# A change to a kernel

A Trainium2 kernel in raw Bass. Each change is traced through the code before it is run; then its result is given, and at the end why.

## The inputs

From the reference program:

~~~python
D_MODEL = 1024
BATCH = 1
SEQ = 512
DEPTH = 1
EPS = 1e-6
HG_HEADS = 8
HG_DK = 128
HG_DV = D_MODEL // HG_HEADS
HG_KW = HG_HEADS * HG_DK
HG_VW = HG_HEADS * HG_DV
HG_CHUNK = 32
CONV_WIDTH = D_MODEL
CONV_K = 31
IN_SIZES = (HG_KW, HG_KW, HG_VW, HG_VW, CONV_WIDTH, CONV_WIDTH, D_MODEL, D_MODEL)
IN_SPLITS = tuple(int(s) for s in np.cumsum(IN_SIZES)[:-1])
N_IN = sum(IN_SIZES)
PEER_HEADS = 8
PEER_NKEYS = 128
PEER_EXPERTS = PEER_NKEYS * PEER_NKEYS
PEER_DQ = 256
PEER_TOPK = 16
PEER_BLOCK = 128
DEPTH_2 = 2
N_MIXERS = 3
HEAD_DIM = 64
BLOCK = 128
D_FF = 4 * D_MODEL
A_HEADS = D_MODEL // HEAD_DIM
A_GROUPS = ((128, 1, 6), (512, 4, 5), (2048, 16, 5))
B_HEADS = D_MODEL // (2 * HEAD_DIM)
C_HEADS = D_MODEL // HEAD_DIM
C_KV_HEADS = 4
C_GROUP = C_HEADS // C_KV_HEADS
GRID_W = 64
ROPE_THETA = 10000.0
AXIS_ROPE_DIM = HEAD_DIM // 2
NUM_BUCKETS = 32
REL_MAX_DISTANCE = 1024
REL_BIAS_HEADS = A_HEADS
_drawn_inputs = setup_inputs
def setup_inputs(seed=0):
    out = dict(first_inputs(seed))
    for name, value in second_inputs(seed + 1).items():
        if name != "x":
            out[name + "_2"] = value
    return out
def setup_inputs(seed=0):
    import zlib
    import numpy as np
    out = dict(_drawn_inputs(seed))
    spreads = {}
    factors = {'ada_b': 2.876,
     'norm1_g': 6.731,
     'hg_norm_g': 8.0,
     'conv_b': 7.927,
     'conv_ln_g': 8.0,
     'conv_ln_b': 8.0,
     'norm2_g': 6.133,
     'norm_mix_g_2': 4.848,
     'norm_final_g_2': 8.237,
     'b_lambda_2': 4.903,
     'b_subln_g_2': 46.441,
     'norm_mlp_g_2': 3.424}
    for name, (base, spread) in spreads.items():
        noise = np.random.default_rng([zlib.crc32(name.encode()), seed]).standard_normal(out[name].shape)
        drawn = base * np.exp(spread * noise) if base else spread * noise
        out[name] = jnp.asarray(drawn.astype(out[name].dtype))
    for name, factor in factors.items():
        out[name] = (out[name] * factor).astype(out[name].dtype)
    return out
~~~

## The kernel

This version passes the check below. Parts that the changes do not touch are left out, as marked.

~~~python
import itertools
from contextlib import ExitStack, contextmanager
import numpy as np
import concourse.bass as bass
from concourse import mybir
from concourse.alu_op_type import AluOpType as ALU
P = 128
T = 512
D = 1024
KT = D // P
TT = T // P
EPS = 1e-6
HEADS = 8
CONV_K = 31
LEVELS = (64, 32, 16, 8, 4, 2, 1)
PEER_HEADS, NKEYS, TOPK = 8, 128, 16
SLOTS = PEER_HEADS * TOPK
A_HEADS = 16
A_GROUPS = ((128, 1, 6), (512, 4, 5), (2048, 16, 5))
B_HEADS = 8
GROUPS = 16
# ... lines 22 to 28 stand in the diff
LOWEST = -3.0e38
STRIP = T + (TT - 1) * P
RING = 4
BANKS = 4
Q_ADA1, Q_HEADS, Q_GATES, Q_WA, Q_WB, Q_WOUT, Q_WQ, Q_PEER = 0, 2, 6, 10, 11, 12, 13, 15
Q_QKV_A, Q_WO_A, Q_MLP_A = 47, 50, 51
Q_QKV_B, Q_WO_B, Q_MLP_B, Q_END = 59, 62, 63, 71
N_SPLIT = 8 * (Q_END - Q_HEADS)
# ... lines 37 to 50 left out
class Steps:
    def __init__(self, eng, sem):
        self.eng, self.sem, self.count, self.regs = eng, sem, 0, []
# ... lines 54 to 58 left out
    def mark(self, ins):
        ins.then_inc(self.sem, 1)
        self.count += 1
    def wait(self):
        self.eng.wait_ge(self.sem, self.value())
    def done(self, ins):
        self.mark(ins)
        self.wait()
# ... lines 67 to 73 left out
        at = self.count
# ... lines 75 to 80 left out
def build(nc, panels, xT, cols, consts, lmask, keysT, oh, rel, blam, ada_rest, u_rows, v_rows, outT, gdram, adram, btab, strips_dram):
    F32 = mybir.dt.float32
    U32 = mybir.dt.uint32
    ACT = mybir.ActivationFunctionType
    AX = mybir.AxisListType
    v_, s_, g_, t_ = nc.vector, nc.scalar, nc.gpsimd, nc.tensor
    ctx = ExitStack()
    with ctx:
# ... lines 89 to 91 left out
        def both(name, shape):
            with nc.sbuf_tensor(name, shape, F32) as t:
                pass
            return t, ctx.enter_context(nc.sbuf_tensor(name + "_r", shape, F32R))
        def sem(name):
            return ctx.enter_context(nc.semaphore(name))
        ps = ctx.enter_context(nc.psum_tensor("ps", [P, 8, 512], F32))
# ... lines 99 to 109 left out
        with nc.sbuf_tensor("arena", [P, 27520], F32) as arena:
# ... lines 111 to 120 left out
        ident, iota = cst[:, 0:P], cst[:, P:2 * P]
        def view(at, *shape):
            n = int(np.prod(shape))
            a = arena[:, at:at + n]
            if len(shape) == 1:
                return a
            names = "abcd"[:len(shape)]
            return a.rearrange("p (" + " ".join(names) + ") -> p " + " ".join(names),
                               **{names[k]: shape[k] for k in range(1, len(shape))})
        og, cv, sga, sgb = (view(4096 * n, KT, T) for n in range(4))
        og_r, cv_r, sga_r = parts[:3]
        at = 4096
# ... lines 133 to 164 left out
        qpeer = view(0, 16, T)
        gbuf = [view(16384, NKEYS, 64), view(8192, NKEYS, 64)]
        ky = view(8192, 16, P)
        srep = view(26624, P)
# ... lines 169 to 186 stand in the diff
        piu = sb("piu", [P, 2, SLOTS], U32)
        pif = piu[:].rearrange("p a b -> p (a b)").bitcast(F32).rearrange("p (a b) -> p a b", a=2)
        slot = sb("slot", [P, 3, SLOTS])
        slotT = sb("slotT", [P, 3, P])
# ... lines 191 to 194 left out
        act_in = view(16384, 4, DENSE)
        gi = view(17920, 2, 2 * DENSE_TILES, 512)
# ... lines 197 to 219 left out
        w_slot = [sem(f"w_slot{i}") for i in range(RING)]
        hi_ready, lo_ready = sem("hi_ready"), sem("lo_ready")
        gemm_done = sem("gemm_done")
        bank_free = [sem(f"bank_free{i}") for i in range(BANKS)]
# ... lines 224 to 227 left out
        dve_step, ones_set = sem("dve_step"), sem("ones_set")
# ... lines 229 to 242 left out
            "cv_ready", "mean_done", "xc_ready", "cvn_ready", "cvs_ready"))
        m_ready, lnsq_ready, upre = sem("m_ready"), sem("lnsq_ready"), sem("upre")
        x_high, warm, summed = sem("x_high"), sem("warm"), sem("summed")
        sc_done, sc_sb, ky_in = sem("sc_done"), sem("sc_sb"), sem("ky_in")
# ... lines 247 to 253 stand in the diff
        rows_in = [sem(f"rows_in{i}") for i in range(U_BUFS)]
        u_done, v_done = sem("u_done"), sem("v_done")
        gate_ps, gated_ps, hid_high = sem("gate_ps"), sem("gated_ps"), sem("hid_high")
        a_in = [sem(f"a_in{i}") for i in range(4)]
        vt_done, vt_sb = sem("vt_done"), sem("vt_sb")
        v_copied, v_turned = sem("v_copied"), sem("v_turned")
        g_in = [sem(f"g_in{i}") for i in range(2)]
# ... lines 261 to 263 left out
        for s in range(2):
            att.append({n: sem(f"{n}_{s}") for n in (
# ... lines 266 to 269 left out
        b_high, b_out = sem("b_high"), sem("b_out")
        bsq_ready = sem("bsq_ready")
        out_done, carried = sem("out_done"), sem("carried")
        def hot_at(n):
# ... lines 274 to 290 stand in the diff
            return cc[:, COLS[name] + k:COLS[name] + k + 1]
        @block.sync
        def _(sp):
            for j in range(RING):
                sp.dma_start(ring[:, j], panels[j]).then_inc(w_slot[j], 16)
# ... lines 296 to 314 stand in the diff
            sp.wait_ge(out_done, 64)
        @block.tensor
        def _(pe):
            not_split = [8 * Q_HEADS]
            def start_panel(q8, j, split, unit=8):
                if unit == 4:
                    pe.wait_ge(lo_ready, q8 * 4 + (j + 1 - not_split[0]))
                    pe.wait_ge(bank_free[j], q8 * 1 + 0)
# ... lines 323 to 325 left out
                else:
                    pe.wait_ge(w_slot[j % RING], q8 * 32 + 16 * (j // RING + 1))
                if not (isinstance(q8, int) and q8 * 2 + j // BANKS == 0):
                    pe.wait_ge(bank_free[j % BANKS], q8 * 2 + j // BANKS)
            def panel(q8, j, x, n=T, unit=8, ready=None, ks=range(KT)):
# ... lines 331 to 345 left out
                if ks[-1] == KT - 1:
                    last.then_inc(gemm_done, 1)
            def two_panels(q8, x, ready):
# ... lines 349 to 351 left out
                for k in range(KT):
                    pe.wait_ge(ready[0], ready[1] + k + 1)
                    for j in range(2):
# ... lines 355 to 357 left out
                        ins = t_.matmul(out, ring_r[:, j, k, :], xh[:, k, :], start=False, stop=(k == KT - 1))
                        if k == KT - 1:
                            ins.then_inc(gemm_done, 1)
# ... lines 361 to 393 left out
            for s in range(2):
                pe.wait_ge(gemm_done, 8 * s + 8)
# ... lines 396 to 478 left out
            def conv_mean(k):
                pe.wait_ge(cv_ready, k + 1)
                ins = t_.matmul(ps[:, 6, :], ones[:], cv[:, k, :], start=(k == 0), stop=(k == KT - 1))
# ... lines 482 to 540 left out
            for o in range(1, 4):
                first = 2 * Q_PEER + (FIRST + (HOT + BETWEEN) * (o - 1)) // 4
# ... lines 543 to 557 left out
            def up(q, r=None):
# ... lines 559 to 562 left out
            def down(s, q, par, g):
# ... lines 564 to 594 left out
            def attention(s, r, q_qkv, q_wo):
# ... lines 596 to 638 left out
                def weighted(n, par, hh, u, kt):
# ... lines 640 to 644 left out
                    ins = t_.matmul(ps[:, 6 + (hh if s == 0 else 0), :], vtok[:, kt, n * P:(n + 1) * P] if s else vs[:, par, kt, :],
# ... lines 646 to 727 left out
        def _(act):
# ... lines 729 to 734 left out
            def high(q8, j):
                if isinstance(q8, int) and 8 * q8 + j >= 8 * Q_END:
                    return
                act.wait_ge(w_slot[j % RING], q8 * 32 + 16 * (j // RING + 1))
                s_.activation(high_w[:, j % RING], ring[:, j % RING], ACT.Copy).then_inc(hi_ready, 1)
# ... lines 740 to 785 left out
            def high_x(r):
# ... lines 787 to 789 left out
                for k in range(KT):
                    act.wait_ge(upre, n + k + 1)
                    if r < 2:
                        ins = s_.activation(uT_r[:, k, :], sq[:, k, :], ACT.Identity, bias=ada[:, 24 * r + k:24 * r + k + 1])
                    else:
                        ins = s_.activation(uT_r[:, k, :], sq[:, k, :], ACT.Copy)
# ... lines 796 to 835 left out
            def head(h, hh, q8, ahead, before=True, last=False):
# ... lines 837 to 850 left out
                s_.activation(vb[:, hh], ps[:, 2, :].rearrange("p (a b) -> p a b", a=TT), ACT.Copy).then_inc(bank_free[2], 1)
# ... lines 852 to 903 left out
            def gates_pair(i):
                q8 = i + Q_GATES
                for par in range(2):
                    j0 = 4 * par
                    taken(q8, j0)
                    act.wait_ge(bank_free[1], q8 * 2 + par)
                    s_.activation(sg[:, 1, :], ps[:, 0, :], ACT.Sigmoid).then_inc(bank_free[0], 1)
# ... lines 911 to 920 left out
                    for j, dst in ((2, sga), (3, sgb)):
                        taken(q8, j0 + j)
                        to = dst[:, 2 * i + par:2 * i + par + 1, :] if isinstance(i, int) else dst[:, bass.ds(i * 2 + par, 1), :]
                        s_.activation(to, ps[:, j:j + 1, :], ACT.Sigmoid).then_inc(bank_free[j], 1)
# ... lines 925 to 960 left out
            def score_copy(hp):
                act.wait_ge(sc_done, hp + 1)
                s_.activation(qpeer[:, hp, :], ps[:, 4 + hp % 4, :], ACT.Copy).then_inc(sc_sb, 1)
            for j in range(16):
                taken(Q_WQ, j)
                s_.activation(qpeer[:, j, :], ps[:, j % BANKS, :], ACT.Copy).then_inc(bank_free[j % BANKS], 1)
                high(Q_WQ, j + 3)
                if j >= 2:
# ... lines 969 to 976 stand in the diff
                high(Q_PEER + n // 8, n % 8 + 3)
                act.wait_ge(bank_free[j], 2 * Q_PEER + n // 4 + 1)
                act.dma_start(adram[n:n + 1].rearrange("n p t -> p n t"), to.unsqueeze(1)).then_inc(a_out[j], 16)
            def gate_exps(o):
                act.wait_ge(gate_in, o + 1)
                s_.activation(slot[:, 2, :], slot[:, 2, :], ACT.Exp).then_inc(gate_exp, 1)
            def gates_out(o, n):
                half, t0 = n // 16, 4 * (n % 16)
                if n == 16 and o == 1:
# ... lines 986 to 1006 stand in the diff
                    act.wait_ge(g_in[g % 2], 16 * (g // 2 + 1))
                if m >= 2:
                    act.wait_ge(hid_ready[0], m - 1)
                s_.activation(ps[:, chain_bank(m), 0:DENSE].rearrange("p (a t) -> p a t", t=64), gi[:, g % 2, :, 64 * k:64 * k + 64],
                              ACT.Copy).then_inc(gate_ps, 1)
            def hid_top(m):
                act.wait_ge(gated_ps, m + 1)
                s_.activation(hid[1 - m // 8 % 2][0][:, m % 8, 0:DENSE], ps[:, chain_bank(m), 0:DENSE], ACT.Copy).then_inc(hid_high, 1)
# ... lines 1015 to 1058 stand in the diff
                hid_top(m)
                if m + 4 < 8 * GROUPS:
                    fetch(m + 4)
                if s % 8 == 0 and s // 8 + 2 < GROUPS:
                    act.wait_ge(gate_ps, s + 8)
                    gates(s // 8 + 2)
                if m + 2 < 8 * GROUPS:
                    gate_copy(m + 2)
                taken(q + s // 8, s % 8)
                high(q + s // 8, s % 8 + 3)
                if s == 110:
                    act.wait_ge(v_done, SLOTS)
                    s_.activation(ysb, ps[:, 5:7, :].rearrange("p a b -> p (a b)"), ACT.Copy).then_inc(ysb_ready, 1)
            last_before(2, Q_PEER + 31)
            def up(s, q, g, par, first=False):
                for j in range(8):
# ... lines 1075 to 1079 left out
                    s_.activation(gel[:, j % 4, :], ps[:, j % BANKS, :], ACT.Relu).then_inc(bank_free[j % BANKS], 1)
                    high(q, j + 3)
            def down(q):
# ... lines 1083 to 1096 left out
            def attention(s, r, q_qkv):
# ... lines 1098 to 1171 left out
                for b in range(BANKS):
                    act.wait_ge(bank_free[b], 2 * (q_qkv + 3))
# ... lines 1174 to 1216 left out
        def _(ve):
# ... lines 1218 to 1329 left out
            for n in range(16):
# ... lines 1331 to 1333 left out
                if k == 0:
                    ins = v_.tensor_scalar(ada_front[:, s, :], rows, small[:, 0:1], None, ALU.mult)
                else:
                    ve.wait_ge(gemm_done, n)
                    ins = v_.scalar_tensor_tensor(out=ada_front[:, s, :], in0=rows, scalar=small[:, k:k + 1], in1=ada_front[:, s, :],
# ... lines 1339 to 1374 left out
            def ada_add(h, hh, n):
                ve.wait_ge(ada_in[n % 2], h * 32 + 16 * (n // 2 + 1))
                k = 4 * hh + n
                for half in range(2):
                    part = ada_in_buf[n % 2][:, 0, T * half:T * half + T]
                    if k == 0:
                        ins = v_.tensor_scalar(ada_sum[half], part, small[:, 0:1], None, ALU.mult)
                    else:
                        if half == 0:
                            ve.wait_ge(ada_used, h * 4 + n)
                        ins = v_.scalar_tensor_tensor(out=ada_sum[half], in0=part, scalar=small[:, k:k + 1], in1=ada_sum[half],
                                                      op0=ALU.mult, op1=ALU.add)
                ins.then_inc(ada_used, 1)
            def head(h, hh, q8, before=True, sets=None):
# ... lines 1389 to 1395 left out
                for n in range(TT):
                    ins = v_.tensor_tensor_scan(out=bb[:, n * P:(n + 1) * P], data0=ones[:], data1=lf[:, n * P:(n + 1) * P],
# ... lines 1398 to 1400 left out
                def differences(n):
                    l, r, m = seg(bb, LEVELS[n])
                    dl, dr, _ = seg(db[:, n % 2, :], LEVELS[n])
# ... lines 1404 to 1432 left out
                for n in range(7):
# ... lines 1434 to 1438 left out
                    dl, dr, _ = seg(db[:, n % 2, :], LEVELS[n])
                    ql, qr, _ = seg(q, LEVELS[n])
                    kl, kr, _ = seg(k, LEVELS[n])
                    xl, xr, _ = seg(sq[:, n, :], LEVELS[n])
# ... lines 1443 to 1462 left out
            def conv_pair(i):
                q8 = i + Q_GATES
                for par in range(2):
# ... lines 1466 to 1469 left out
                    v_.tensor_tensor(glu[:, PAD:PAD + T], ps[:, 1, :], sg[:, 1, :], ALU.mult).then_inc(bank_free[1], 1)
                    ve.wait_ge(bank_free[1], q8 * 2 + (par + 1))
# ... lines 1472 to 1491 left out
            def gated(j):
                taken(Q_WA, j)
                v_.tensor_tensor(sga[:, j, :], sga[:, j, :], ps[:, j % BANKS, :], ALU.mult).then_inc(bank_free[j % BANKS], 1)
# ... lines 1495 to 1514 left out
            for j in range(KT):
                taken(Q_WB, j)
                v_.tensor_tensor(sgb[:, j, :], sgb[:, j, :], ps[:, j % BANKS, :], ALU.mult).then_inc(bank_free[j % BANKS], 1)
                ve.wait_ge(bank_free[j % BANKS], 2 * Q_WB + j // BANKS + 1)
                S.done(v_.tensor_tensor(sga[:, j, :], sga[:, j, :], sgb[:, j, :], ALU.add))
                split_to(uT_r[:, j, :], sga_r[:, j, :], sga[:, j, :]).then_inc(m_ready, 1)
            def residual(q8, j, gain=None, n=T):
                taken(q8, j)
                if gain is not None:
                    ins = v_.scalar_tensor_tensor(out=hT[:, j, 0:n], in0=ps[:, j % BANKS, 0:n], scalar=ada[:, gain + j:gain + j + 1],
                                                  in1=hT[:, j, 0:n], op0=ALU.mult, op1=ALU.add)
                else:
                    ins = v_.tensor_tensor(hT[:, j, :], ps[:, j % BANKS, :], hT[:, j, :], ALU.add)
                ins.then_inc(bank_free[j % BANKS], 1)
# ... lines 1529 to 1531 left out
            def best(values_of, spare, vals, idx, first=False):
                S.done(v_.max(vals[:, 0:8], values_of))
                v_.max_index(idx[:, 0:8], vals[:, 0:8], values_of)
                S.done(v_.match_replace(spare, vals[:, 0:8], values_of, LOWEST))
                S.done(v_.max(vals[:, 8:16], spare))
                return v_.max_index(idx[:, 8:16], vals[:, 8:16], spare)
            h_tok = ps[:, 5:7, :].rearrange("p a b -> p (a b)")
            dots_done, sums_done = itertools.count(), itertools.count()
            def dot():
# ... lines 1541 to 1543 left out
                ve.wait_ge(rows_in[k % U_BUFS], 16 * (k // U_BUFS + 1))
                v_.tensor_tensor_reduce(out=u_buf[k % U_BUFS], in0=u_buf[k % U_BUFS], in1=h_tok, scale=1.0, scalar=0.0,
                                        op0=ALU.mult, op1=ALU.add, accum_out=act_s[:, k:k + 1]).then_inc(u_done, 1)
            def expert_sum():
                k = next(sums_done)
                ve.wait_ge(rows_in[k % V_BUFS], 16 * (len(range(k % V_BUFS, SLOTS, U_BUFS)) + k // V_BUFS + 1))
                if k == 0:
                    ins = v_.tensor_scalar(h_tok, v_buf[0], act_s[:, 0:1], None, ALU.mult)
                else:
                    ve.wait_ge(v_done, k)
# ... lines 1554 to 1571 stand in the diff
                for h in range(PEER_HEADS):
                    S.mark(best(cand[:, 256 * h:256 * h + 256], crep[:], tops[:, h, :], posu[:, h * TOPK:(h + 1) * TOPK]))
                    if h in dots_in_route.get(o, ()):
                        dot()
                S.wait()
                g3 = slot[:, 2, :].rearrange("p (h k) -> p h k", k=TOPK)
                v_.tensor_tensor(g3, tops[:], tops[:, :, 0:1].broadcast_to([P, PEER_HEADS, TOPK]), ALU.subtract).then_inc(gate_in, 1)
                S.mark(v_.tensor_scalar(piu[:, 0, :], posu[:], 4, None, ALU.logical_shift_right))
                S.done(v_.tensor_scalar(piu[:, 1, :], posu[:], 15, None, ALU.bitwise_and))
                S.done(v_.tensor_copy(pif, piu[:]))
                for s in range(2):
# ... lines 1583 to 1586 left out
                    S.done(v_.tensor_tensor(o4, o4, hix[:, :, s, :].unsqueeze(2).broadcast_to([P, PEER_HEADS, TOPK, TOPK]), ALU.mult))
# ... lines 1588 to 1593 left out
                S.done(v_.tensor_reduce(gsum[:, :, 0], g3, AX.X, ALU.add))
                S.done(v_.reciprocal(gsum[:, :, 1], gsum[:, :, 0]))
                to = gate_s.rearrange("p (h k) -> p h k", k=TOPK) if o == 0 else g3
                v_.tensor_tensor(to, g3, gsum[:, :, 1:2].broadcast_to([P, PEER_HEADS, TOPK]), ALU.mult).then_inc(slot_ready, 1)
# ... lines 1598 to 1604 stand in the diff
                    v_.tensor_tensor(is_b[:, four, :], iota.unsqueeze(1).broadcast_to([P, 4, P]),
                                     ps[:, 4, P + 4 * n:P + 4 * n + 4].unsqueeze(2).broadcast_to([P, 4, P]),
# ... lines 1607 to 1618 stand in the diff
                if o < 3:
# ... lines 1620 to 1628 stand in the diff
                v_.tensor_tensor(rest, ps[:, chain_bank(m), 0:DENSE], top, ALU.subtract).then_inc(hid_ready[0], 1)
            def tile(s, g, j, par):
                S.done(v_.tensor_tensor(gel[:, j % 4, :], gel[:, j % 4, :], rstd[:], ALU.mult))
                S.done(v_.tensor_tensor(gel[:, j % 4, :], gel[:, j % 4, :], gel[:, j % 4, :], ALU.mult))
                split_to(hid[par][0][:, j, :], hid[par][1][:, j, :], gel[:, j % 4, :]).then_inc(hid_ready[s], 1)
            def up(s, q, g, par):
# ... lines 1635 to 1637 left out
            def down(s, q, r=None):
                residuals(q, 40 if s == 0 else None, r)
            def hidden(s, q8, groups):
                up(s, q8, 0, 0)
                with S.loop(groups // 2 - 1, 48 if s else 32) as i:
                    up(s, i * 4 + (q8 + 1), i * 2 + 1, 1)
                    down(s, i * 4 + (q8 + 2))
                    up(s, i * 4 + (q8 + 3), i * 2 + 2, 0)
                    down(s, i * 4 + (q8 + 4))
                e = q8 + 2 * groups - 3
                up(s, e, groups - 1, 1)
                down(s, e + 1)
# ... lines 1650 to 1660 stand in the diff
            for s in range(8 * (GROUPS - 1)):
                gated_act(s + 8)
                for _ in range(sums_in_slot[s]):
                    expert_sum()
                hid_rest(s + 8)
                residual(q + s // 8, s % 8, 40, DENSE)
                if 116 <= s:
                    for k in (2 * (s - 116), 2 * (s - 116) + 1):
                        if k == 0:
                            ve.wait_ge(yt_ready, 1)
                        S.mark(v_.scalar_tensor_tensor(out=hT[:, k, DENSE:T], in0=ps[:, 5 + k // 4, (k % 4) * P:(k % 4 + 1) * P],
                                                       scalar=ada[:, 40 + k:41 + k], in1=hT[:, k, DENSE:T], op0=ALU.mult, op1=ALU.add))
            S.wait()
            down(0, q + GROUPS - 1, 3)
            norms_2_3()
            def attention(s, q_qkv):
# ... lines 1677 to 1679 left out
                for j in range(24):
                    taken(q_qkv, j)
                    bank = ps[:, j % BANKS, :]
                    if j < 8:
                        ins = v_.scalar_tensor_tensor(out=qT[:, j, :], in0=bank, scalar=-0.125, in1=rstd[:], op0=ALU.mult, op1=ALU.mult)
                    elif j < 16:
                        ins = v_.tensor_tensor(kT[:, j - 8, :], bank, rstd[:], ALU.mult)
                    else:
                        if j >= 18:
                            ve.wait_ge(vt_done, 8 * s + j - 17)
                        ins = v_.tensor_tensor(vf[:, j % 2, :], bank, rstd[:], ALU.mult)
                    ins.then_inc(bank_free[j % BANKS], 1)
                    if s == 0 and j == 7:
# ... lines 1693 to 1695 left out
                        S.wait()
# ... lines 1697 to 1735 left out
                def root_b(u):
# ... lines 1737 to 1745 left out
                    for step in range(3):
                        S.done(v_.tensor_tensor(t, y, y, ALU.mult))
                        S.done(v_.scalar_tensor_tensor(out=t, in0=t, scalar=-0.5, in1=x, op0=ALU.mult, op1=ALU.mult))
                        ins = v_.scalar_tensor_tensor(out=y, in0=t, scalar=1.5, in1=y, op0=ALU.add, op1=ALU.mult)
                        if step < 2:
                            S.done(ins)
                    ins.then_inc(rs_sqrt, 1)
# ... lines 1753 to 1773 left out
                if s == 0:
# ... lines 1775 to 1778 left out
                    S.wait()
# ... lines 1780 to 1794 left out
                    v_.tensor_tensor(wg[:], wg[:], gm[:, 2, :].unsqueeze(1).broadcast_to([P, 3, TT]), ALU.mult).then_inc(al_ready, 1)
# ... lines 1796 to 1833 left out
        def _(po):
            po.sem_inc(g_evac, 1)
            for s in (v_free, og_ready, gmm_done, att[0]["pt_ready"], att[1]["pt_ready"], att[0]["o_ready"]):
                po.sem_inc(s, 2)
            for s in bank_free:
                po.sem_inc(s, 4)
            for s in (f_ready, lvl_evac, o_copied, att[1]["o_ready"]):
                po.sem_inc(s, 1)
            def low(i, j):
                po.wait_ge(hi_ready, i * RING + (j + 1))
# ... lines 1844 to 1848 left out
            def first_attention():
                a = att[0]
                for b in range(BANKS):
                    po.wait_ge(bank_free[b], 2 * Q_WO_A)
                po.wait_ge(vt_sb, 8)
                stage_v(a, 0)
                po.wait_ge(lo_ready, 8 * (Q_WO_A - Q_HEADS) + RING - 1)
                stage_halves(a, 1)
                stage_v(a, 1)
                for n in range(6):
                    po.wait_ge(a["lg_done"], 8 * n + 8)
                    stage_halves(a, n + 2)
                    po.wait_ge(a["av_done"], 2 * n + 2)
                    stage_v(a, n + 2)
            def stage_halves(a, n):
# ... lines 1864 to 1866 left out
                def staged(ins):
                    ins.then_inc(a["staged"], 1)
                    po.wait_ge(a["staged"], done)
                if n:
                    po.wait_ge(a["v_staged"], n)
                for hh in range(2):
                    own, other = rows[hh], rows[1 - hh]
                    q2, k2, kl = (q0, q1)[hh], (k0, k1)[hh], (kl0, kl1)[hh]
                    if n < 3:
                        g_.tensor_tensor(kl[other, :], kT[other, n, :], kT[other, n, :], ALU.subtract).then_inc(a["zeroed"], 1)
                        po.wait_ge(a["zeroed"], 2 * n + hh + 1)
# ... lines 1878 to 1889 left out
            def low_b(a, u):
                po.wait_ge(b_high, u + 1)
# ... lines 1892 to 1897 left out
            for j in range(RING):
                low(at_gates, j)
            for k in range(KT):
                for j in range(RING):
                    if j == 2:
                        po.wait_ge(og_high, k + 1)
                        g_.tensor_tensor(og_r[:, k, :], og[:, k, :], sq_r[:, k, :], ALU.subtract).then_inc(og_low, 1)
                    low(at_gates + 1 + k, j)
            at_a = 8 * (Q_WO_A - Q_HEADS) // RING
            at_peer = 8 * (Q_PEER - Q_HEADS) // RING
            with po.Fori(0, at_peer - at_gates - KT - 1) as i:
# ... lines 1909 to 1914 stand in the diff
                                      in_offset=bass.IndirectOffsetOnAxis(ap=expert[:, k:k + 1], axis=0))\
                  .then_inc(rows_in[k % U_BUFS], 16)
            def gather_v(k):
                if k == 0:
                    po.wait_ge(u_done, SLOTS)
                    po.wait_ge(hot_ready, 5 * 32 * DENSE_TILES)
                if k == 2:
                    po.wait_ge(gmm_done, 32 * DENSE_TILES + 2)
                if k >= V_BUFS:
                    po.wait_ge(v_done, k - V_BUFS + 1)
# ... lines 1925 to 1935 stand in the diff
                        gather_u(k)
                for k in range(SLOTS):
                    if v_behind[k] == n:
                        gather_v(k)
            with po.Fori(0, at_a - at_peer - 16 * GROUPS // RING) as i:
                for j in range(RING):
                    low(i + (at_peer + 16 * GROUPS // RING), j)
            for j in range(RING - 1):
                low(at_a, j)
                if j == 0:
                    po.wait_ge(lo_ready, 8 * (Q_WO_A - Q_HEADS) + 1)
                    po.wait_ge(bank_free[0], 2 * Q_QKV_A + 3)
# ... lines 1948 to 1960 left out
def lay_out(inputs):
# ... lines 1962 to 1965 left out
    def hidden(up, down, groups):
        up = up.reshape(groups, 8, P, KT, P)
        out = [up[0]]
        for g in range(groups):
            if g + 1 < groups:
                out.append(up[g + 1])
            out.append(down[g])
        return out
    ada = np.asarray(f["ada_w"][0]).reshape(KT, P, 6, 1024).transpose(2, 0, 1, 3).reshape(48, P, 1024)
    z = pan(f["w_in"][0])[0].reshape(8, 8, P, KT, P)
    zq, zf, zi, zg, zca, zcb, zga, zgb = z
    seq = [np.concatenate([ada[8:16], ada[0:8]]).reshape(16, P, KT, P)]
    seq.append(np.stack([zf, zq, zi, zg], 1).reshape(32, P, KT, P))
    seq.append(np.stack([zcb, zca, zga, zgb], 1).reshape(32, P, KT, P))
# ... lines 1980 to 1986 stand in the diff
    panels = np.concatenate(seq, 0)
    assert panels.shape[0] == 8 * Q_END
    def c(a):
        return np.asarray(a).reshape(-1, P).T
    conv = f["conv_w"][0].reshape(CONV_K, KT, P).transpose(2, 1, 0).reshape(P, KT * CONV_K)
    cols = np.concatenate([
# ... lines 1993 to 1997 left out
    s_, t_ = np.arange(P)[:, None], np.arange(P)[None, :]
# ... lines 1999 to 2021 left out
def kernel(**inputs):
# ... lines 2023 to 2031 left out
    gdram = nc.dram_tensor("gdram", [DENSE_TILES, 2, P, NKEYS, 64], F32, kind="Internal").ap()
    btab = nc.dram_tensor("btab", [2, A_HEADS, 1024], F32, kind="Internal").ap()
    strips_dram = nc.dram_tensor("strips_dram", [2 * A_HEADS, P, STRIP], F32, kind="Internal").ap()
    adram = nc.dram_tensor("adram", [8 * GROUPS, P, DENSE], F32, kind="Internal").ap()
# ... lines 2036 to 2039 left out
~~~

## The check

Each version is built for the chip and then run in the instruction-level simulator with its race detector on. The run must end, and the outputs must be finite and agree with the reference within bounds. A version can fail by a data race, a semaphore race, a deadlock, NaN or inf, wrong values, a read of memory that it has not written, or a refusal by the build. The simulator fills memory that was never written with NaN and refuses most reads of bytes that still belong to an earlier tile.

## Change 1, to the kernel above

~~~diff
--- before.py
+++ after.py
@@ -22,7 +22,7 @@
 DENSE = T - P
 DENSE_TILES = DENSE // P
 ORDER = (3, 0, 1, 2)
-FIRST, HOT, BETWEEN = 24, 24, 12
+FIRST, HOT, BETWEEN = 28, 24, 8
 U_BUFS, V_BUFS = 5, 4
 LAMBDA_INIT = 0.8 - 0.6 * float(np.exp(-0.3))
 NEG = -1.0e30
@@ -169,18 +169,20 @@
         st_f = st[:].rearrange("p a b -> p (a b)")
         is_b = st_f[:, 0:8 * P].rearrange("p (a c) -> p a c", c=P)
         gated_a = st_f[:, 8 * P:16 * P].rearrange("p (a c) -> p a c", c=P)
-        ranked = view(24576, TT, 16, TOPK)
-        ranked_at = arena[:, 25600:26624].bitcast(U32).rearrange("p (t a b) -> p t a b", t=TT, b=TOPK)
+        ranked = view(16384, TT, 16, TOPK)
+        ranked_at = arena[:, 17408:18432].bitcast(U32).rearrange("p (t a b) -> p t a b", t=TT, b=TOPK)
         sc4, ix4 = view(0, TT, 16, TOPK), view(1024, TT, 16, TOPK)
+        ix_s = view(18432, 16, TOPK)
         cand = view(24576, 2048)
         oneh = cand
-        slot_a = cand[:, 0:P]
+        slot_a, gate_c = cand[:, 0:P], cand[:, P:2 * P]
         u_buf = [view(2048 + D * n, D) for n in range(U_BUFS)]
         v_buf = [view(24576, D), view(25600, D), st_f[:, 0:D], st_f[:, D:2 * D]]
         expert = arena[:, 26752:26880].bitcast(U32)
         gate_s, act_s = view(26880, SLOTS), view(27008, SLOTS)
         ysb = view(24576, D)
         gel_first = [view(10240 + DENSE * j, DENSE) for j in range(4)]
+        gel_kept = [view(2048 + DENSE * j, DENSE) for j in range(8)]
         gel_then = [view(7168, DENSE), view(7552, DENSE), act_out[:, 0, 0:DENSE], view(27136, DENSE)]
         tops = sb("tops", [P, PEER_HEADS, TOPK])
         posu = sb("posu", [P, SLOTS], U32)
@@ -247,7 +249,8 @@
         gate_in, gate_exp, slot_ready, slot_tr = (sem(n) for n in (
             "gate_in", "gate_exp", "slot_ready", "slot_tr"))
         hot_ready, gmm_done, g_evac = (sem(n) for n in ("hot_ready", "gmm_done", "g_evac"))
-        g_first, g_out, g_last = ([sem(f"{n}{i}") for i in range(c)] for n, c in (("g_first", 2), ("g_out", 2), ("g_last", 4)))
+        g_out, g_last = ([sem(f"{n}{i}") for i in range(c)] for n, c in (("g_out", 2), ("g_last", 4)))
+        all_ranked = sem("all_ranked")
         a_out = [sem(f"a_out{i}") for i in range(4)]
         expert_ready, h_token, act_ready, ysb_ready, yt_ready = (sem(n) for n in (
             "expert_ready", "h_token", "act_ready", "ysb_ready", "yt_ready"))
@@ -274,17 +277,19 @@
             return FIRST + (HOT + BETWEEN) * (n // 32) + (n % 32) * HOT // 32
         def shared(total, parts, n):
             return (n + 1) * total // parts - n * total // parts
-        dots_in_route = {1: (3, 4, 5, 6, 7), 2: (1, 3, 5, 7), 3: (1, 3, 5, 7)}
-        dots_hot = {1: 38, 2: 38, 3: 39}
-        dot_at, sum_at = [], []
+        LATE = 14
+        dots_in_route = {1: (0, 2, 4, 6)}
+        dots_hot = {1: 41, 2: 41, 3: 42}
+        dot_at = [FIRST - 10 + h for h in dots_in_route[1]]
         for o in range(1, 4):
-            start = FIRST + (HOT + BETWEEN) * (o - 1)
-            dot_at += [start - (9 if o == 1 else 12) + h for h in dots_in_route[o]]
             dot_at += [hot_at(32 * (o - 1) + n) for n in range(32) for _ in range(shared(dots_hot[o], 32, n))]
         sums_in_slot = [shared(SLOTS - 8, 108, s) if s < 108 else 0 for s in range(8 * GROUPS)]
-        sum_at = [-3] * 4 + [-1] * 4 + [s for s in range(8 * GROUPS) for _ in range(sums_in_slot[s])]
+        sum_at = [-8, -7, -6, -5, -4, -3, -2, -1] + [s for s in range(8 * GROUPS) for _ in range(sums_in_slot[s])]
         assert len(dot_at) == len(sum_at) == SLOTS
         block = ctx.enter_context(nc.Block())
+        def gates_of(n):
+            first = 512 * ((n + GROUPS - 1) % GROUPS)
+            return gdram.rearrange("a h j i t -> j (a h) (i t)")[:, :, first:first + 512]
         def chain_bank(n):
             return 4 if n % 2 == 0 else 7
         def col(name, k=0):
@@ -296,19 +301,22 @@
             def load(i, j):
                 sp.wait_ge(gemm_done, i * RING + (j + 1))
                 sp.dma_start(ring[:, j], panels[i * RING + (RING + j)]).then_inc(w_slot[j], 16)
-            up_loads = 8 * (Q_PEER + GROUPS) // RING - 1
+            up_loads = 8 * (Q_PEER + GROUPS) // RING - 2
+            def first_gates(n):
+                sp.wait_ge(g_last[3 - 3 * n], 32)
+                sp.dma_start(gi[:, n], gates_of(n)).then_inc(g_in[n], 16)
             with sp.Fori(0, up_loads) as i:
                 for j in range(RING):
                     load(i, j)
-            for h in range(2):
-                sp.wait_ge(g_first[h], 16 * (DENSE_TILES - h))
-            sp.wait_ge(g_out[0], 112 * DENSE_TILES)
-            sp.wait_ge(g_last[0], 32)
-            for g in range(2):
-                sp.dma_start(gi[:, g], gdram.rearrange("a h j i t -> j (a h) (i t)")[:, :, 512 * g:512 * g + 512]).then_inc(g_in[g], 16)
-            with sp.Fori(0, 8 * Q_END // RING - 1 - up_loads) as i:
+            sp.wait_ge(g_out[0], 128 * DENSE_TILES)
+            sp.wait_ge(g_out[1], 128 * (DENSE_TILES - 1))
+            first_gates(0)
+            for j in range(RING):
+                load(up_loads, j)
+            first_gates(1)
+            with sp.Fori(0, 8 * Q_END // RING - 2 - up_loads) as i:
                 for j in range(RING):
-                    load(i + up_loads, j)
+                    load(i + (up_loads + 1), j)
             for n in range(4):
                 sp.wait_ge(u_ready, 50 + 2 * n)
                 sp.dma_start(outT[:, 2 * n:2 * n + 2], sq[:, 2 * n:2 * n + 2]).then_inc(out_done, 16)
@@ -969,8 +977,12 @@
                     score_copy(j - 2)
             def early(n):
                 j = n % BANKS
+                act.wait_ge(gemm_done, 8 * Q_PEER + n + 1)
+                if n >= 8 * (GROUPS - 1):
+                    s_.activation(gel_kept[n % 8], ps[:, j, 0:DENSE], ACT.Gelu).then_inc(bank_free[j], 1)
+                    high(Q_PEER + n // 8, n % 8 + 3)
+                    return
                 to = (gel_first if n < FIRST else gel_then)[j]
-                act.wait_ge(gemm_done, 8 * Q_PEER + n + 1)
                 if n >= 4:
                     act.wait_ge(a_out[j], 16 * (n // 4))
                 s_.activation(to, ps[:, j, 0:DENSE], ACT.Gelu).then_inc(bank_free[j], 1)
@@ -986,21 +998,19 @@
                     for j in range(4):
                         act.wait_ge(a_out[j], 16 * (FIRST // 4))
                 if n % 16 == 0 and o > 1:
-                    act.wait_ge(g_first[half], 16 * (o - 1))
-                    act.wait_ge(g_out[half], 112 * (o - 1))
+                    act.wait_ge(g_out[half], 128 * (o - 1))
                 act.wait_ge(gmm_done, 32 * (o - 1) + n + 3)
                 s_.activation(gbuf[half][:, :, t0:t0 + 4].rearrange("p i t -> p t i"),
                               ps[:, 7, :].rearrange("p (a b) -> p a b", a=4), ACT.Copy).then_inc(g_evac, 1)
             def store_gates(o, half, piece):
                 act.wait_ge(g_evac, 32 * (o - 1) + 16 * half + 17)
-                done = g_last[piece % 4] if (o, half) == (3, 1) else g_out[half] if piece else g_first[half]
+                done = g_last[piece % 4] if (o, half) == (3, 1) else g_out[half]
                 rows = slice(16 * piece, 16 * piece + 16)
                 act.dma_start(gdram[o - 1, half, :, rows, :], gbuf[half][:, rows, :]).then_inc(done, 16)
             def gates(g):
-                act.dma_start(gi[:, g % 2], gdram.rearrange("a h j i t -> j (a h) (i t)")[:, :, 512 * g:512 * g + 512])\
-                   .then_inc(g_in[g % 2], 16)
+                act.dma_start(gi[:, g % 2], gates_of(g)).then_inc(g_in[g % 2], 16)
             def fetch(m):
-                act.dma_start(act_in[:, m % 4:m % 4 + 1, :], adram[m:m + 1].rearrange("n p t -> p n t")).then_inc(a_in[m % 4], 16)
+                act.dma_start(act_in[:, m % 4:m % 4 + 1, :], adram[m - 8:m - 7].rearrange("n p t -> p n t")).then_inc(a_in[m % 4], 16)
             def gate_copy(m):
                 g, k = m // 8, m % 8
                 if k == 0:
@@ -1015,44 +1025,46 @@
             early(0)
             score_copy(14)
             score_copy(15)
-            exps_behind = {8: 0, 20: 1, FIRST + HOT + 6: 2, FIRST + 2 * HOT + BETWEEN + 6: 3}
+            exps_behind = {5: 0, 22: 1, FIRST + HOT + 4: 2, FIRST + 2 * HOT + BETWEEN + 4: 3}
             for n in range(1, 8 * GROUPS):
                 o, at = (n - FIRST) // (HOT + BETWEEN) + 1, (n - FIRST) % (HOT + BETWEEN)
-                hots = n >= FIRST and at < HOT
+                hots = 0 < o <= DENSE_TILES and at < HOT
                 if hots:
                     gates_out(o, at // 3 * 4 + at % 3)
                 early(n)
                 if hots and at % 3 == 2:
                     gates_out(o, at // 3 * 4 + 3)
-                if n >= FIRST and HOT // 2 <= at < HOT // 2 + 8:
+                if 0 < o <= DENSE_TILES and HOT // 2 <= at < HOT // 2 + 8:
                     store_gates(o, 0, at - HOT // 2)
-                if n >= FIRST and o < 3 and HOT <= at < HOT + 8:
+                if 0 < o < DENSE_TILES and HOT <= at < HOT + 8:
                     store_gates(o, 1, at - HOT)
                 if o == 3 and at == HOT - 1:
-                    for piece in (0, 4, 1, 5, 2, 6, 3, 7):
+                    for piece in (7, 3, 0, 4, 1, 5, 2, 6):
                         store_gates(o, 1, piece)
                 if n in exps_behind:
                     gate_exps(exps_behind[n])
-                if n == 8 * GROUPS - 7:
+                if n == 8 * GROUPS - 9:
                     act.wait_ge(u_done, SLOTS)
                     s_.activation(act_s[:], act_s[:], ACT.Gelu).then_inc(act_ready, 1)
-                    act.wait_ge(g_first[0], 16 * DENSE_TILES)
-                    act.wait_ge(g_out[0], 112 * DENSE_TILES)
-                    for m in range(4):
+                if n == 8 * GROUPS - 4:
+                    act.wait_ge(g_out[0], 128 * DENSE_TILES)
+                    for j in range(4):
+                        act.wait_ge(a_out[j], 16 * (2 * GROUPS - 2))
+                    for m in range(8, 12):
                         fetch(m)
                 if n == 8 * GROUPS - 2:
                     act.wait_ge(hot_ready, 5 * 32 * DENSE_TILES)
                     for m in range(2):
                         gate_copy(m)
-            for j in range(4):
-                act.wait_ge(a_out[j], 16 * 2 * GROUPS)
-            for m in range(8):
-                if m % 2 == 0:
-                    act.wait_ge(g_last[m // 2], 32)
+                    for q in range(4):
+                        act.wait_ge(g_last[q], 32)
+                    for m in range(4):
+                        hid_top(m)
+                        gate_copy(m + 2)
+            for m in range(4, 8):
                 hid_top(m)
-                fetch(m + 4)
                 gate_copy(m + 2)
-            act.wait_ge(g_out[1], 112 * (DENSE_TILES - 1))
+            act.wait_ge(g_out[1], 128 * (DENSE_TILES - 1))
             q = Q_PEER + GROUPS
             for s in range(8 * (GROUPS - 1)):
                 m = s + 8
@@ -1554,18 +1566,22 @@
                     ins = v_.scalar_tensor_tensor(out=h_tok, in0=v_buf[k % V_BUFS], scalar=act_s[:, k:k + 1], in1=h_tok,
                                                   op0=ALU.mult, op1=ALU.add)
                 ins.then_inc(v_done, 1)
+            def rank(tt, hp):
+                return best(qpeer[:, hp, tt * P:(tt + 1) * P], srep[:], ranked[:, tt, hp, :], ranked_at[:, tt, hp, :])
+            others = [(tt, hp) for hp in range(16) for tt in ORDER[1:]]
+            at_once = len(others) - LATE
             for hp in range(16):
                 ve.wait_ge(sc_sb, hp + 1)
-                for tt in ORDER:
-                    ins = best(qpeer[:, hp, tt * P:(tt + 1) * P], srep[:], ranked[:, tt, hp, :], ranked_at[:, tt, hp, :])
+                ins = rank(ORDER[0], hp)
+                for n in range(hp * at_once // 16, (hp + 1) * at_once // 16):
+                    ins = rank(*others[n])
             S.done(ins)
-            S.mark(v_.tensor_copy(sc4, ranked))
-            S.done(v_.tensor_copy(ix4, ranked_at))
+            S.done(v_.tensor_copy(ix_s, ranked_at[:, ORDER[0]]))
             def route(o, tt):
                 if o >= 2:
                     ve.wait_ge(hot_ready, 5 * 32 * (o - 1))
-                hsc = sc4[:, tt].rearrange("p (h s) k -> p h s k", s=2)
-                hix = ix4[:, tt].rearrange("p (h s) k -> p h s k", s=2)
+                hsc = (sc4 if o else ranked)[:, tt].rearrange("p (h s) k -> p h s k", s=2)
+                hix = (ix4[:, tt] if o else ix_s).rearrange("p (h s) k -> p h s k", s=2)
                 S.done(v_.tensor_tensor(cand.rearrange("p (h i j) -> p h i j", h=PEER_HEADS, i=TOPK),
                                         hsc[:, :, 0, :].unsqueeze(3).broadcast_to([P, PEER_HEADS, TOPK, TOPK]),
                                         hsc[:, :, 1, :].unsqueeze(2).broadcast_to([P, PEER_HEADS, TOPK, TOPK]), ALU.add))
@@ -1598,7 +1614,8 @@
                 ve.wait_ge(slot_ready, 3 * o + 3)
             def one_hots(o):
                 ve.wait_ge(slot_tr, o)
-                S.done(v_.tensor_copy(slot_a, ps[:, 4, 0:P]))
+                S.mark(v_.tensor_copy(slot_a, ps[:, 4, 0:P]))
+                S.done(v_.tensor_copy(gate_c, ps[:, 4, 2 * P:3 * P]))
                 for n in range(32):
                     ve.wait_ge(gmm_done, 32 * (o - 1) + n + 1)
                     four = slice(4 * (n % 2), 4 * (n % 2) + 4)
@@ -1607,12 +1624,18 @@
                                      ALU.is_equal).then_inc(hot_ready, 1)
                     for k in range(4):
                         now = 4 * n + k
-                        v_.scalar_tensor_tensor(out=gated_a[:, 4 * (n % 2) + k], in0=iota, scalar=slot_a[:, now:now + 1],
-                                                in1=ps[:, 4, 2 * P + now:2 * P + now + 1].broadcast_to([P, P]),
-                                                op0=ALU.is_equal, op1=ALU.mult).then_inc(hot_ready, 1)
+                        v_.tensor_scalar(gated_a[:, 4 * (n % 2) + k], iota, slot_a[:, now:now + 1], gate_c[:, now:now + 1],
+                                         ALU.is_equal, ALU.mult).then_inc(hot_ready, 1)
                     for _ in range(shared(dots_hot[o], 32, n)):
                         dot()
             route(0, ORDER[0])
+            for n in range(at_once, len(others)):
+                ins = rank(*others[n])
+            S.done(ins)
+            S.mark(v_.tensor_copy(sc4, ranked))
+            v_.tensor_copy(ix4, ranked_at).then_inc(all_ranked, 1)
+            ve.wait_ge(all_ranked, 1)
+            S.wait()
             route(1, ORDER[1])
             for o in range(1, 4):
                 one_hots(o)
@@ -1620,9 +1643,12 @@
                     route(o + 1, ORDER[o + 1])
             def gated_act(m):
                 ve.wait_ge(gate_ps, m + 1)
-                ve.wait_ge(a_in[m % 4], 16 * (m // 4 + 1))
+                if m < 8:
+                    ve.wait_ge(bank_free[m % BANKS], 2 * (Q_PEER + GROUPS) - 1 + m // BANKS)
+                else:
+                    ve.wait_ge(a_in[m % 4], 16 * (m // 4 - 1))
                 chain = ps[:, chain_bank(m), 0:DENSE]
-                v_.tensor_tensor(chain, act_in[:, m % 4, :], chain, ALU.mult).then_inc(gated_ps, 1)
+                v_.tensor_tensor(chain, gel_kept[m] if m < 8 else act_in[:, m % 4, :], chain, ALU.mult).then_inc(gated_ps, 1)
             def hid_rest(m):
                 ve.wait_ge(hid_high, m + 1)
                 top, rest = (part[:, m % 8, 0:DENSE] for part in hid[1 - m // 8 % 2])
@@ -1650,11 +1676,11 @@
                 down(s, e + 2, 5 if s == 1 else 7)
             ve.wait_ge(act_ready, 1)
             S.done(v_.tensor_tensor(act_s[:], act_s[:], gate_s[:], ALU.mult))
-            for _ in range(4):
+            for _ in range(6):
                 expert_sum()
             for m in range(8):
                 gated_act(m)
-                if m % 2:
+                if m in (1, 3):
                     expert_sum()
                 hid_rest(m)
             q = Q_PEER + GROUPS
@@ -1909,6 +1935,8 @@
                 for j in range(RING):
                     low(i + (at_gates + KT + 1), j)
             def gather_u(k):
+                if k == 3:
+                    po.wait_ge(all_ranked, 1)
                 if k >= U_BUFS:
                     po.wait_ge(u_done, k - U_BUFS + 1)
                 g_.indirect_dma_start(out=u_buf[k % U_BUFS], out_offset=None, in_=u_rows,
@@ -1925,11 +1953,11 @@
                 g_.indirect_dma_start(out=v_buf[k % V_BUFS], out_offset=None, in_=v_rows,
                                       in_offset=bass.IndirectOffsetOnAxis(ap=expert[:, k:k + 1], axis=0))\
                   .then_inc(rows_in[k % V_BUFS], 16)
-            u_behind = [14] * U_BUFS + [at + 4 for at in dot_at[:SLOTS - U_BUFS]]
-            v_behind = [8 * GROUPS - 6 + k for k in range(V_BUFS)] + [8 * GROUPS + at + 3 for at in sum_at[:SLOTS - V_BUFS]]
+            u_behind = [13, 14, 15, 20, 21] + [at + 3 for at in dot_at[:SLOTS - U_BUFS]]
+            v_behind = [8 * GROUPS - 9 + k for k in range(V_BUFS)] + [8 * GROUPS + at + 3 for at in sum_at[:SLOTS - V_BUFS]]
             for n in range(16 * GROUPS):
                 low(at_peer + n // RING, n % RING)
-                if n == 14:
+                if n == 13:
                     po.wait_ge(expert_ready, 1)
                 for k in range(SLOTS):
                     if u_behind[k] == n:
@@ -1980,7 +2008,7 @@
     seq += [pan(f["w_a"][0])[0], pan(f["w_b"][0])[0], pan(f["w_out"][0])[0], pan(f["peer_wq"][0])[0]]
     up = f["peer_u"][0].reshape(NKEYS, P, KT, P).transpose(0, 3, 2, 1)
     up, down = (w.reshape(16, 8, P, KT, P) for w in (up, pan(f["peer_v"][0])))
-    seq += [*up, *down]
+    seq += [*up, *np.roll(down, 1, 0)]
     for s, (qkv, wo) in enumerate((("a_w_qkv_2", "a_w_o_2"), ("b_w_qkv_2", "b_w_o_2"))):
         seq += [pan(f[qkv][0])[0], pan(f[wo][0])[0]]
         seq += hidden(pan(f["mlp_w_in_2"][s])[0], pan(f["mlp_w_out_2"][s]), 4)
~~~

### Trace

1. Hunks, in order.
- `FIRST, HOT, BETWEEN` = 28, 24, 8: slot schedule.
- `ranked`, `ranked_at` move to 16384..18432; new `ix_s` 18432..18688, `gate_c` = cand[128:256], `gel_kept` 2048..5120.
- `g_first` dropped, `all_ranked` added.
- Dot and sum schedules; `gates_of` rotates groups by one.
- SP: one load round fewer before the gate loads, `first_gates`, an unrolled round.
- `early`: panels n>=120 stay in SBUF.
- `store_gates`, `gates` and `fetch` take new semaphores and indices.
- Act main loop: exponentials at 5, 22, 56, 88; piece order; chain start at n=126.
- DVE: 14 ranks deferred past `route(0)`; `gate_c` operand; `gated_act` from `gel_kept`; six sums first.
- Pool: `gather_u(3)` waits; gather slots move. `lay_out`: `np.roll(down, 1, 0)`.

2. Slot arithmetic. HOT+BETWEEN is 32, so o=1 covers n=28..59, o=2 60..91, o=3 92..123, and 124..127 give o=4. For n=1..27, (n-28)//32+1 is 0. The guards `0 < o <= DENSE_TILES` exclude both ends. Half-1 stores at at=24..31 fit the period exactly. FIRST//4=7 and 32//4=8, so PE's printed `first` stays integral. Dots: 4+41+41+42=128; sums: 8+120=128. The PE interleave at 543 to 557 is left out.

3. Are the new rank buffers free? `cand` is 24576..26624, `srep` 26624..26752 and `expert` 26752..26880, so `route(0)` overlaps no ranked bytes. `gbuf[0]` (16384..24576) is first written at n=28, behind `act.wait_ge(gmm_done, ...)`, which needs one-hots that DVE issues after `ix4` is copied. The passing code already overwrites that region while the up panels run, so their input is elsewhere. Earlier tenants of 16384 are in lines left out.

4. Deferred ranks. `others` has 48 entries, hp-major; `at_once`=34. At hp=0 the trip covers n=0..1 (hp 0); at hp=8, n=17..18 (hp 5..6); at hp=15, n=31..33 (hp 10..11). None outruns `sc_sb`. Left over are 34..47, hp 11..15, i.e. `qpeer` floats 5632..8192. Could a gather overwrite those? `u_buf[0..2]` end at 5120; `u_buf[3]` begins at 5120 and reaches hp 11. `if k == 3: po.wait_ge(all_ranked, 1)` closes it. Gathers 0..2 follow `expert_ready`, after hp 4..9 were ranked.
`gel_then[0]` at 7168 overlaps hp 14. It is first written at n=28, after Act's n=22 wait on the second `gate_in`, which is past `all_ranked`. `sc4` and `ix4` (0..2048) are written after the last rank's `S.done`, and `S.wait()` plus `all_ranked` cover both copies before `route(1)`.

5. Can these waits lock? Pool stops at 13 for `expert_ready`, which `route(0)` raises before it waits for Act's exponential at n=5; even that exponential needs only low parts through about panel 5. Pool stops at 20 for `all_ranked`, which needs DVE alone after `route(0)`. At 21 it issues gather 4, then gather 5, which waits `u_done` 1: dot 0, placed in `route(1)` before its `gate_in`. Dots 0..3 need gathers at 13, 14, 15, 20. Act's n=22 wait needs dot 3, whose gather at 20 comes before panel 22's low part. No cycle.
In the hot phase, gather k+5 follows dot k by three slots. For o=1, dot 9 falls at hot 4 and its gather at slot 31, which needs Act only through slot 28. For o=3, five dots at 42/32 span at least three hots, so Act needs only earlier hots. The last gathers come by slot 118, and n=119 waits for `u_done` 128.

6. `gate_c`. Both pointer scalars are fp32 SBUF [P,1] columns in a `tensor_scalar`; the Trainium skill's VectorE page asks two such scalars to share a dtype, and they do. `S.done` follows both copies, so the read-after-write hazard that page warns of is fenced. Who overwrites them? `gather_v(0)` into 24576 waits `hot_ready` 480, and the next route waits 160*(o-1).

7. `gel_kept`. It covers `u_buf[0..2]`. Are dots still reading when n=120 writes? `if n == 8 * GROUPS - 9: act.wait_ge(u_done, SLOTS)` runs at n=119, just before. DVE's read waits `bank_free[m % 4]` >= 61+m//4. Panel n sets 30+n//4+1: n=120 gives 61, n=124 gives 62; matched. Where `hid` lies is left out. The old g_last[m//2] waits fit hid[1] at 8192..16384; if hid[0] is 0..8192, `hid_top(12)` (2048) waits `gated_ps` 13, and `hid_rest(8)` waits `hid_high` 9, which Act raises only after `gated_ps` 9. Either is behind the kept reads.

8. Rotation. Chain m=0..7 must be expert group 15. `gates_of(0)` starts at 512*15, rows 120..127; rolled `down[0]` is group 15; `gel_kept` holds panels 120..127. For m>=8, `adram[m-8]`, gates row group g-1 and rolled down agree; m=127 reads adram[119], which is stored. `a_in` is 16*(m//4-1): m=8 gives 16 and m=12 gives 32, correct with fetches starting at 8.

9. Store semaphores. `g_out[0]` totals 8*16*3=384 and `g_out[1]` 256 from o=1,2; every wait is for a full issued total, so the partial-count hazard in the Trainium skill's DMA page is avoided. At `gates_out(o, 0)` for o=2 exactly 128 have been issued. `g_last[3]` gets pieces 7 and 3, 32 in all: rows 112..127 cover group 15. `g_last[0]` covers rows 0..7 for `first_gates(1)`. `gates(2)` onward follows waits for all `g_last` at n=126 and `g_out[1]` before the loop. `gi` and `act_in` lie in `gbuf[0]`, whose readers finish at `g_out[0]` 384, awaited on SP and at n=124.

10. SP. up_loads=62-2=60; rounds 0..59, then 60, then 61..140 (80 trips): 141 in all, as before. Panels 244..247 (n=124..127) wait behind `first_gates(0)`. Does that starve Act? Their first user is `high` in `early(121)`; the `g_last` stores were issued at n=115, whose `g_evac` count 97 Act itself supplied. Closed.

11. Chain start inside n=126. DVE does six sums first: gathers 0..3 at slots 119..122, 4 at 123, 5 at 124, needing v_done 1 and 2. Sum 6 follows `gated_act(1)` (gather slot 125) and sum 7 `gated_act(3)` (slot 126); `early(126)` already supplied high parts through 129. Act's `gate_copy(5)` waits `hid_ready` 4, i.e. `hid_rest(3)`, behind sum 7; reachable. `gated_act(4..6)` need early(124..126), done; `gated_act(7)` needs early(127), which follows the block, and DVE reaches it only after `hid_rest(3)` has freed Act. Panel 250 for `high` at 127 needs gemm 247, panel 246. No lock. Bank 4 is free at `hot_ready` 480, bank 7 by Act's own evacuations.

12. Weighing: every printed suspicion closed. The riskiest new access is `gel_kept` over `u_buf`, closed by the `u_done` wait at n=119; next is gather 3 over unranked scores, closed by `all_ranked`. What remains is unseen: PE's gate-matmul interleave and earlier tenants of 16384. The forecast is that the version passes.

Verdict before the run: it passes the check (chance of passing: 82 in 100).

### Result

The version passed the check. It also gave the right result on a Trainium2 chip.

## Why change 1 passed

A near version failed with a data race:

~~~text
RaceCondition: Single-core race (core 0)
READ(arena) without proper synchronization with prior op WRITE(arena) which is DVE instruction #1153, but this READ is only synchronized with DVE instructions through #1152.
Prior Instruction I-20269 : DVE Max out=[dt.float32@arena_set+16800:[[27520, 128], [1, 8]]] in=[dt.float32@arena_set+5248:[[27520, 128], [1, 128]]]  update:S[dve_step]++1
Current Instruction I-20271 : DVE MaxIndex wait:S[dve_step]>=495 out=[dt.uint32@arena_set+17824:[[27520, 128], [1, 8]]] in=[dt.float32@arena_set+16800:[[27520, 128], [1, 8]], dt.float32@arena_set+5248:[[27520, 128], [1, 128]]] 
~~~

From that version to this one:

~~~diff
--- before.py
+++ after.py
@@ -1029,5 +1029,5 @@
             for n in range(1, 8 * GROUPS):
                 o, at = (n - FIRST) // (HOT + BETWEEN) + 1, (n - FIRST) % (HOT + BETWEEN)
-                hots = n >= FIRST and at < HOT
+                hots = 0 < o <= DENSE_TILES and at < HOT
                 if hots:
                     gates_out(o, at // 3 * 4 + at % 3)
@@ -1035,7 +1035,7 @@
                 if hots and at % 3 == 2:
                     gates_out(o, at // 3 * 4 + 3)
-                if n >= FIRST and HOT // 2 <= at < HOT // 2 + 8:
+                if 0 < o <= DENSE_TILES and HOT // 2 <= at < HOT // 2 + 8:
                     store_gates(o, 0, at - HOT // 2)
-                if n >= FIRST and o < 3 and HOT <= at < HOT + 8:
+                if 0 < o < DENSE_TILES and HOT <= at < HOT + 8:
                     store_gates(o, 1, at - HOT)
                 if o == 3 and at == HOT - 1:
@@ -1575,5 +1575,5 @@
                 ins = rank(ORDER[0], hp)
                 for n in range(hp * at_once // 16, (hp + 1) * at_once // 16):
-                    rank(*others[n])
+                    ins = rank(*others[n])
             S.done(ins)
             S.done(v_.tensor_copy(ix_s, ranked_at[:, ORDER[0]]))
~~~

The easiest place to break is the mark after the interleaved ranks. `best` returns its second `max_index` unmarked, and `S.done(ins)` calls `ins.then_inc(self.sem, 1)` on whatever instruction `ins` names, then adds one to the count. This version has `ins = rank(*others[n])`, so the increment sits on the last rank issued, at the place in the order where it is counted.

The near version dropped `ins =`. At hp=15 `ins` was then still the final `max_index` of `rank(ORDER[0], 15)`, and `others[31..33]` had been issued after it with waits already fixed. The late increment raised `dve_step` one early for all three.

The message fits. Output 16800 is `ranked` + 416, i.e. tt=1, hp=10, which is `others[31]`; input 5248 is `qpeer` for the same pair. Its MaxIndex wait for 495 is met without Max #1153, and the message says it is ordered only through #1152, likely the wrongly marked instruction.

The deciding rule is from the code: an increment must be attached where its count is taken. The Trainium skill's VectorE page adds that the pipeline drain does not make a same-engine read after write safe. The other risks, the early gathers and `gel_kept`, are held by `all_ranked` and the `u_done` wait.

The trace in hindsight. The forecast was right. Steps 4 and 7 decided it, with `all_ranked` and the `u_done` wait. Step 4 relied on "the last rank's `S.done`" and never asked which instruction `ins` names, nor did any step for the first such `S.done`; the near version failed there.

Step 10 is false in "whose `g_evac` count 97 Act itself supplied": Act supplies 96, and the first comes from `po.sem_inc(g_evac, 1)`. The other counts recompute.

Step 7 guessed where `hid` lies, and steps 2, 3 and 12 left the PE interleave and the earlier tenants of 16384 open. The clean run found no fault in either, and the chip run gave the right result.

To carry over. When a change issues more instructions between an instruction kept in a variable and the call that marks it, check that the variable names the last one issued; a later increment on an earlier instruction lets every wait counted in between pass one step early.
